# A change to a kernel

A Trainium2 kernel in Tile. Each change is traced through the code before it is run; then its result is given, and at the end why.

## The inputs

From the reference program:

~~~python
D_MODEL = 1024
BATCH = 1
SEQ = 1024
DEPTH = 2
CHUNK = 64
CONV_W = 4
D_FF = 4 * D_MODEL
NORM_EPS = 1e-6
L2_EPS = 1e-6
MIX_W = D_MODEL // 2
MIX_OUT = 2 * MIX_W
GDN_HEADS = 4
GDN_DK = MIX_W // GDN_HEADS
GDN_DV = MIX_W // GDN_HEADS
GLA_HEADS = 4
GLA_DK = MIX_W // (2 * GLA_HEADS)
GLA_DV = MIX_W // GLA_HEADS
GLA_GATE_RANK = 16
GLA_TAU = 16.0
GLA_LOG_GATE_MIN = -1.0
SSD_HEADS = 8
SSD_P = MIX_W // SSD_HEADS
SSD_GROUPS = 2
SSD_STATE = 128
RWKV_HEADS = 8
RWKV_DK = MIX_W // RWKV_HEADS
RWKV_W_RANK = 64
RWKV_A_RANK = 64
RWKV_G_RANK = 128
RWKV_GN_EPS = 64e-5
N_EVEN = (DEPTH + 1) // 2
N_ODD = DEPTH // 2
A_QK = GDN_HEADS * GDN_DK
A_V = GDN_HEADS * GDN_DV
A_QKV = 2 * A_QK + A_V
B_QK = GLA_HEADS * GLA_DK
B_V = GLA_HEADS * GLA_DV
EVEN_SPLITS = (A_QKV, A_V, GDN_HEADS, GDN_HEADS, B_QK, B_QK, B_V, B_V, GLA_GATE_RANK)
EVEN_IN = sum(EVEN_SPLITS)
C_X = SSD_HEADS * SSD_P
C_BC = SSD_GROUPS * SSD_STATE
C_XBC = C_X + 2 * C_BC
D_HK = RWKV_HEADS * RWKV_DK
~~~

The reference program's inputs, by name, type and shape:

~~~text
x: float32 [1, 1024, 1024]
norm_mix_w: float32 [2, 1024]
norm_mlp_w: float32 [2, 1024]
mlp_w1: float32 [2, 1024, 4096]
mlp_w2: float32 [2, 4096, 1024]
final_norm_w: float32 [1024]
even_w_in: float32 [1, 1024, 3608]
gdn_conv_w: float32 [1, 4, 1536]
gdn_a_log: float32 [1, 4]
gdn_dt_bias: float32 [1, 4]
gdn_norm_w: float32 [1, 128]
gla_gate_w2: float32 [1, 16, 256]
gla_gate_b: float32 [1, 256]
gla_norm_w: float32 [1, 128]
even_w_out: float32 [1, 1024, 1024]
odd_w_in: float32 [1, 1024, 3336]
ssd_conv_w: float32 [1, 4, 1024]
ssd_conv_b: float32 [1, 1024]
ssd_dt_bias: float32 [1, 8]
ssd_a_log: float32 [1, 8]
ssd_d: float32 [1, 8]
ssd_norm_w: float32 [1, 512]
rwkv_mu: float32 [1, 1792]
rwkv_w0: float32 [1, 512]
rwkv_w2: float32 [1, 64, 512]
rwkv_a0: float32 [1, 512]
rwkv_a2: float32 [1, 64, 512]
rwkv_g2: float32 [1, 128, 512]
rwkv_k_k: float32 [1, 512]
rwkv_k_a: float32 [1, 512]
rwkv_r_k: float32 [1, 8, 64]
rwkv_gn_w: float32 [1, 512]
rwkv_gn_b: float32 [1, 512]
odd_w_out: float32 [1, 1024, 1024]
~~~

## The kernel

This version passes the check below. Parts that the changes do not touch are left out, as marked.

~~~python
from collections import deque
from contextlib import ExitStack, contextmanager
import concourse.bass as bass
import concourse.tile as tile
from concourse import mybir
from concourse.masks import make_identity
FP32 = mybir.dt.float32
F32R = mybir.dt.float32r
BF16 = mybir.dt.bfloat16
AF = mybir.ActivationFunctionType
ALU = mybir.AluOpType
AX = mybir.AxisListType
MULT, ADD, SUB = ALU.mult, ALU.add, ALU.subtract
PSUM = bass.MemoryType.PSUM
DRAM = bass.MemoryType.DRAM
SEQ, D, FF = 1024, 1024, 4096
NT = SEQ // 128
# ... lines 18 to 24 left out
def heads(t, n):
    return t.rearrange("p (h d) -> p h d", h=n)
class Trunk:
    def __init__(self, ctx, tc, io):
        self.tc, self.nc, self.io = tc, tc.nc, io
        pool = lambda name, bufs, **kw: ctx.enter_context(tc.tile_pool(name=name, bufs=bufs, **kw))
        self.const = pool("const", 1)
        self.hn = pool("hn", 4)
# ... lines 33 to 43 left out
        self.tasks, self.pace, self.acc = [], 1, 0
        self.steps = 0
        self.consts()
    def scope(self, ctx, cls, **bufs):
        self.pools[cls] = (ctx.enter_context(self.tc.tile_pool(name="t" + cls, bufs=1)), bufs)
# ... lines 49 to 54 left out
    def urgent(self):
        return self.tc.high_priority(offset=self.tc.cur_priority)
    def name(self, s):
        self.n += 1
        return f"{s}_{self.n}"
    def scratch(self, kind, n, s, dt=FP32, cls=None):
        cls = cls or self.cls
        pool, bufs = self.pools[cls]
        return pool.tile([128, n], dt, tag=kind + cls, name=self.name(s), bufs=bufs[kind])
    def s2(self, s="s", dt=FP32, cls=None):
        return self.scratch("full", 512, s, dt, cls)
    def h2(self, s="h"):
        return self.scratch("half", 256, s)
    def l2(self, s="l"):
# ... lines 69 to 73 left out
    def pd(self):
        return self.psd.tile([128, 512], FP32, tag="pd", name=self.name("pd"))
    def pt(self):
        return self.pst.tile([128, 512], FP32, tag="pt", name=self.name("pt"))
    def pm(self):
        return self.psm.tile([128, 512], FP32, tag="pm", name=self.name("pm"))
# ... lines 80 to 82 left out
        for _ in range(len(self.pend) if n is None else n):
# ... lines 84 to 109 left out
    def dram(self, name, shape):
        return self.dr.tile(shape, FP32, tag=name, name=name)
    def load(self, out, in_, **kw):
        self.nc.sync.dma_start(out=out, in_=in_, **kw)
    store = load
# ... lines 115 to 119 left out
    def act(self, out, in_, func, **kw):
        self.nc.scalar.activation(out=out, in_=in_, func=func, **kw)
    def cp(self, out, in_):
        self.nc.scalar.copy(out=out, in_=in_)
    def vcp(self, out, in_):
        self.nc.vector.tensor_copy(out=out, in_=in_)
    def tt(self, out, a, b, op=MULT, eng=None):
        (eng or self.nc.vector).tensor_tensor(out=out, in0=a, in1=b, op=op)
    def ts(self, out, a, s1, op0, s2=None, op1=None, eng=None):
        kw = {} if op1 is None else {"op1": op1}
        (eng or self.nc.vector).tensor_scalar(out=out, in0=a, scalar1=s1, scalar2=s2, op0=op0, **kw)
    def stt(self, out, a, s, b, op0=MULT, op1=MULT):
        self.nc.vector.scalar_tensor_tensor(out=out, in0=a, scalar=s, in1=b, op0=op0, op1=op1)
# ... lines 133 to 154 left out
    def split(self, hi, lo, src):
        self.cp(hi, src)
        self.tt(lo, src, hi, SUB)
    def piece(self, cols, k0, nk, width, wcol=None):
        st = self.w.tile([128, 560], FP32, tag="wst", name=self.name("wst"), bufs=3)
        v = st[:, 0:nk * width].rearrange("p (k c) -> p k c", k=nk)
        at = 0
        for ap, c0, n in cols:
            self.load(v[:, :, at:at + n], ap[k0 * 128:(k0 + nk) * 128, c0:c0 + n].rearrange("(k p) c -> p k c", p=128))
            at += n
        hi = self.w.tile([128, 560], F32R, tag="whi", name=self.name("whi"))
        lo = self.w.tile([128, 560], F32R, tag="wlo", name=self.name("wlo"))
        with self.urgent():
            if wcol is not None:
                self.tt(v, v, wcol[:, k0:k0 + nk].rearrange("p (k a) -> p k a", a=1).broadcast_to([128, nk, width]), eng=self.nc.gpsimd)
            self.split(hi[:, 0:nk * width], lo[:, 0:nk * width], st[:, 0:nk * width])
        sh = lambda t: t[:, 0:nk * width].rearrange("p (k c) -> p k c", k=nk)
        return sh(hi), sh(lo)
    def feature_tiles(self, W, tiles, hnT, wcol=None):
        w = [[self.piece([(W, c0, 128)], k0, 4, 128, wcol) for k0 in (0, 4)] for c0, _ in tiles]
        for half in range(2):
            hh, hl = hnT[half]
            for pieces, (_, evac) in zip(w, tiles):
                n = len(self.pend)
                ps = self.pd()
                for k in range(8):
                    hi, lo = (t[:, k % 4, :] for t in pieces[k // 4])
# ... lines 182 to 191 left out
    def token_piece(self, cols, width, hnT, evac, halves=(0, 1), mid=None, w=None):
        w = w or self.token_weights(cols, width)
        for half in halves:
# ... lines 195 to 197 left out
            for tt in range(4):
                n = len(self.pend)
                sl = slice(tt * 128, tt * 128 + 128)
                ps = self.pd()[:, 0:width]
                for k in range(8):
                    hi, lo = (t[:, k % 2, :] for t in w[k // 2])
# ... lines 204 to 209 left out
    def hn_half(self):
        return [self.hn.tile([128, 8, 512], F32R, tag="hn", name=self.name("hn")) for _ in range(2)]
    def hn_tiles(self):
        return [self.hn_half() for _ in range(2)]
    def transpose_split(self, halves, dst, t, scale=(None, None), bank=None):
        hh, hl = dst
        sl = slice((t % 4) * 128, (t % 4) * 128 + 128)
        for q in range(2):
# ... lines 218 to 222 left out
            hi, lo, sc = hh[:, 4 * q:4 * q + 4, sl], hl[:, 4 * q:4 * q + 4, sl], scale[q]
# ... lines 224 to 251 left out
    def normed(self, halves, w, share=True, later=None):
        y = [self.s2("y") for _ in range(2)]
        ws = self.halves(w)
        if share:
            self.tt(y[1], halves[1], ws[1], eng=self.nc.gpsimd)
        r = self.rms(halves)
        def scaled():
            self.stt(y[0], halves[0], r, ws[0])
            if share:
                self.act(y[1], y[1], AF.Identity, scale=r)
            else:
                self.stt(y[1], halves[1], r, ws[1])
            return y
        if later is None:
            return scaled()
        self.later(lambda: later(scaled()))
# ... lines 268 to 276 left out
        ps = self.pt()
# ... lines 278 to 286 left out
        keep[key] = k
# ... lines 288 to 294 left out
    def conv_silu2(self, half, ps, cw, ft, keep, bias=None):
        y = self.s2("cy")
        kw = {} if bias is None else {"bias": bias}
        self.act(y, ps, AF.Identity, scale=cw[:, 3, ft:ft + 1], **kw)
# ... lines 299 to 305 left out
        ps = self.pt()
# ... lines 307 to 312 left out
        self.act(th, ps, AF.Tanh, scale=0.5)
# ... lines 314 to 335 left out
    def decay_rows(self, a, n, d_rows):
        w = 8 * n
        fl = lambda t: t.rearrange("p c h -> p (c h)")
        ps = self.pt()
# ... lines 340 to 347 left out
        rows = self.s2("gr")
# ... lines 349 to 355 left out
    def lanes_inverse(self, dN, dU, L, P, eng=None):
# ... lines 357 to 367 left out
    def even_consts(self):
        io, c = self.io, self.const
# ... lines 370 to 392 left out
    def even(self, hnT, d_o, tail):
        nc, io, tc = self.nc, self.io, self.tc
        gp = nc.gpsimd
        W = io["even_w_in"][0]
        with ExitStack() as ctx:
# ... lines 398 to 411 left out
            R = mk(130, name="glaR")
# ... lines 413 to 453 left out
            def gla_gates():
                us, es = [], []
                for q in range(4):
                    pt = self.pt()
# ... lines 458 to 475 left out
            keep = {}
            def qkv_evac(ft):
                kind, h = ft // 4, ft % 4
                def f(half, ps):
# ... lines 480 to 483 left out
                    def turned():
                        pt = self.transpose4(y)
# ... lines 486 to 531 left out
            def gram(c):
                qk = load_qk(c)
                rows = self.l2("gcr")
# ... lines 535 to 555 left out
            def level(c, out):
                U = Ns.pop(c)
# ... lines 558 to 602 left out
            def chain(c, own, out):
                qk = load_qk(c)
                rows = slice(c * 128, c * 128 + 128)
# ... lines 606 to 611 left out
                U, S, gs = own[0], state["S"], (0, 1)
# ... lines 613 to 633 left out
                x2, xd = hd(self.s2("x2")), hd(self.s2("xd"))
# ... lines 635 to 657 left out
            def output(c, qs, x2, A):
                rows = slice(c * 128, c * 128 + 128)
# ... lines 660 to 677 left out
            def grams():
                parts = [gram(c) for c in range(8)]
# ... lines 680 to 685 left out
            def delta():
# ... lines 687 to 696 left out
                for c in range(8):
# ... lines 698 to 701 left out
                    parts = [chains[c], last] + levels[c + 1:c + 2]
# ... lines 703 to 710 left out
            def gla(c):
                rows = slice(c * 128, c * 128 + 128)
# ... lines 713 to 740 left out
                if c < 7:
                    pt = self.pt()[:, 0:256]
# ... lines 743 to 746 left out
                S = gstate["S"]
# ... lines 748 to 782 left out
            def glas():
                parts = [gla(c) for c in range(8)]
# ... lines 785 to 816 left out
            done = {}
# ... lines 818 to 829 left out
    def odd_consts(self):
        nc, io, c = self.nc, self.io, self.const
        gp = nc.gpsimd
# ... lines 833 to 847 left out
        for hh in range(2):
            rs = slice(64 * hh, 64 * hh + 64)
# ... lines 850 to 853 left out
        for rs in (slice(0, 64), slice(64, 128)):
            gp.tensor_tensor(out=self.r_mask[rs, 0:64], in0=self.le[rs, rs], in1=self.ident[rs, rs], op=SUB)
            gp.tensor_copy(out=self.r_mask[rs, 64:128], in_=self.le[rs, rs])
        self.s_nA = self.bc_row(c, io["ssd_a_log"][0], 8, "s_nA")
        self.act(self.s_nA, self.s_nA, AF.Exp)
        self.s_dtb = self.bc_row(c, io["ssd_dt_bias"][0], 8, "s_dtb")
        self.s_dq = self.bc_row(c, io["ssd_d"][0], 8, "s_dq")
        self.ts(self.s_dq, self.s_dq, 0.25, MULT)
    def odd(self, hnT, d_o, tail):
        nc, io, tc = self.nc, self.io, self.tc
        gp = nc.gpsimd
        W = io["odd_w_in"][0]
        with ExitStack() as ctx:
            P = ctx.enter_context(tc.tile_pool(name="odd", bufs=1))
            self.pace = 7
            self.scope(ctx, "c", half=4, lv=6, q=4)
            d_rec = self.dram("d_rec", [4, 2, 128, 8, 4, 128])
            d_v = self.dram("d_rv", [SEQ, 512])
            d_g = self.dram("d_g", [SEQ, 512])
            d_y = self.dram("d_y", [SEQ, 512])
            d_x = self.dram("d_x", [SEQ, 512])
            d_b = self.dram("d_b", [SEQ, 256])
            d_z = self.dram("d_z", [SEQ, 512])
            d_bc = self.dram("d_bc", [8, 128, 2, 2, 128])
            d_ac = self.dram("d_ac", [64, 128])
            d_N = self.dram("d_Nr", [2, 2, 4, 2, 8, 1024])
            d_U = self.dram("d_Ur", [2, 2, 4, 2, 8, 1024])
# ... lines 881 to 887 left out
            keep = {}
            def mixed(y, half, ps, i):
                self.act(y, ps, AF.Identity, scale=omu[:, i:i + 1])
                self.taps(y, ps, self.carry(half, ps, 1, keep, i), [mu[:, 0, i:i + 1]])
                return y
            Q = ExitStack()
            prep = Q.enter_context(tc.tile_pool(name="prep", bufs=1))
# ... lines 895 to 897 left out
            lo, hi = slice(0, 64), slice(64, 128)
            self.load(w2a2[lo], io["rwkv_w2"][0])
            self.load(w2a2[hi], io["rwkv_a2"][0])
            gp.memset(runs, 1.0)
            gp.memset(runs[:, 0:512:64], 0.0)
            pq = lambda s: prep.tile([128, 512], FP32, tag="pq", name=self.name(s), bufs=11)
            sg = [pq("sg") for _ in range(2)]
            g2 = pq("rg2")
            self.load(g2, io["rwkv_g2"][0])
            def wa_evac(half, ps):
                y = mixed(twxa[:, half * 512:half * 512 + 512], half, ps, 12)
                self.act(y[lo], y[lo], AF.Tanh)
            def xg_evac(half, ps):
# ... lines 911 to 913 left out
                def gates():
                    for t in range(4):
                        pg = self.pt()
# ... lines 917 to 920 left out
                        self.store(d_g[r0:r0 + 128], gt)
# ... lines 922 to 925 left out
            rs = lambda o: slice(64 * o, 64 * o + 64)
            def keys_receptance(p):
                g, q = p // 2, p % 2
                ab = lambda s: prep.tile([128, 8, 128], FP32, tag="ab", name=self.name(s), bufs=3)
                v = {}
                def k_evac(half, ps):
# ... lines 932 to 935 left out
                    self.act(sq, kk, AF.Square)
                    cs = slice(half * 512, half * 512 + 512)
                    pu = self.pm() if p < 2 else self.pt()
                    self.mm(pu, w2a2[lo, p * 128:p * 128 + 128], twxa[lo, cs])
                    u = self.s2("u")
                    self.act(u, pu, AF.Tanh, scale=0.5, bias=self.r_w0[:, 0, p:p + 1])
                    self.ts(u, u, 1.0, ADD, eng=gp)
# ... lines 943 to 949 left out
                    def norms():
                        pn = self.pt()
# ... lines 952 to 957 left out
                        self.cp(c8(rx), cols3(rn, 64))
# ... lines 959 to 963 left out
                def r_evac(half, ps):
                    yk, kk, eP, eN = v.pop(half)
                    yr = mixed(pq("yr"), half, ps, p)
                    pa = self.pm() if p < 2 else self.pt()
                    self.mm(pa, w2a2[hi, p * 128:p * 128 + 128], twxa[hi, half * 512:half * 512 + 512])
                    th = pq("th")
                    self.act(th, pa, AF.Tanh, scale=0.5, bias=self.r_a0[:, 0, p:p + 1])
                    def rows():
# ... lines 972 to 974 left out
                        self.stt(ar[:, :, 1:64], k8[:, :, 1:64], -1.0, p8[:, :, 0:63])
                        self.ts(ar[:, :, 0:1], k8[:, :, 0:1], -1.0, MULT)
                        self.store(d_rec[2 * half:2 * half + 2, g, :, q].rearrange("b p c i -> p b (c i)"), ar.rearrange("p (b c) i -> p b (c i)", b=2))
                        self.stt(kk, th, 1.0, kk, ADD, MULT)
                        self.act(th, th, AF.Identity, scale=self.r_kah[:, p:p + 1], bias=self.r_kaq[:, p:p + 1])
                        self.tt(th, th, yk)
                        self.stt(bk[:, :, 0:64], k8, 0.5, n8)
                        self.tt(bk[:, :, 64:128], c8(th), n8)
                        self.tt(th, th, yr, eng=gp)
                        def ends():
                            self.tt(bk, bk, cols3(eC[:, p, half * 8:half * 8 + 8], 128), eng=gp)
# ... lines 986 to 992 left out
                    def grams(ar, bk, j):
                        G = prep.tile([128, 2, 4, 128], FP32, tag="G", name=self.name("G"), bufs=2)
                        pg = [heads(self.pt(), 4) for _ in range(2)]
# ... lines 996 to 1001 left out
                        self.store(d_rec[b, g, :, 4 + 2 * q:6 + 2 * q].rearrange("p o c i -> p (o c i)"), G.rearrange("p o c i -> p (o c i)"))
                        for k in range(2):
                            s = slice(32 * k, 32 * k + 32)
                            self.store(d_N[g, k, b, q].rearrange("x (j i) -> j x i", j=32), G.rearrange("p o c i -> p (o c) i")[s, :, s])
                    def updates(bk):
                        for j in range(2):
                            pu = heads(self.pt(), 4)
                            for i in range(4):
                                self.tr(pu[:, i], bk[:, 4 * j + i, :])
                            bt = heads(self.s2("bt"), 4)
                            self.cp(bt, pu)
                            self.store(d_rec[2 * half + j, g, :, 2 + q], bt)
                    def shares():
                        pb = self.pt()
                        for j in range(4):
                            self.mm(pb[:, 2 * j:2 * j + 2], th[:, j * 128:j * 128 + 128], self.rk2[:, p, :])
                        self.cp(bonus[:, half * 4:half * 4 + 4, 2 * p:2 * p + 2], pb[:, 0:8].rearrange("p (j h) -> p j h", h=2))
                    self.later(lambda: self.later(rows))
                self.feature_tiles(W, [(2056 + p * 128, k_evac), (1544 + p * 128, r_evac)], hnT)
            def values(p):
                def v_evac(half, ps):
                    y = mixed(self.s2("my"), half, ps, 8 + p)
                    def turned():
                        pv = self.transpose4(y)
                        vt = self.s2("vt")
                        self.cp(vt, pv)
                        self.store(d_v[half * 512:half * 512 + 512, p * 128:p * 128 + 128].rearrange("(c p) d -> p c d", p=128),
# ... lines 1029 to 1037 left out
            def xbc_evac(ft):
                def f(half, ps):
                    y = self.conv_silu2(half, ps, self.s_cw, ft, keep, bias=self.s_cb[:, 0, ft:ft + 1])
                    if ft >= 4:
                        kind, gg = (ft - 4) // 2, ft % 2
                        self.store(d_bc[half * 4:half * 4 + 4, :, gg, kind, :].rearrange("c f t -> f c t"), y.rearrange("p (c t) -> p c t", c=4))
                    def turned():
                        pt = self.transpose4(y)
                        xt = self.s2("xt")
                        self.cp(xt, pt)
                        dst = d_x[:, ft * 128:ft * 128 + 128] if ft < 4 else d_b[:, (ft - 4) * 128:(ft - 4) * 128 + 128]
                        self.store(dst[half * 512:half * 512 + 512].rearrange("(c p) d -> p c d", p=128), xt.rearrange("p (c d) -> p c d", c=4))
# ... lines 1050 to 1052 left out
            a, b = slice(0, 32), slice(32, 64)
            h4 = lambda t: heads(t, 4)
            h2 = lambda t: heads(t, 2)
            hds = [(o, q) for o in range(2) for q in range(2)]
            pairs = lambda g: slice(2 * g, 2 * g + 2)
# ... lines 1058 to 1060 left out
            def pre(g, c, out):
                R = heads(self.big(), 8)
                self.load(R, d_rec[c // 4, g, :, :, c % 4])
                G = R[:, 4:8]
                U = G[0:64, :, 0:64]
                for k, s in enumerate((a, b)):
                    self.load(U[s, :, s], d_U[g, k, c // 4].rearrange("q (o c) n -> c (q o) n", o=2)[c % 4].rearrange("h (j i) -> j h i", j=32))
                uv = h4(self.scratch("lv", 256, "uv"))
                self.load(uv[hi], d_v[c * 64:c * 64 + 64, g * 256:g * 256 + 256].rearrange("t (h d) -> t h d", h=4))
                yield
                T, Z = h4(self.scratch("q", 128, "T")), h4(self.scratch("q", 128, "Z"))
                nc.vector.transpose(out=T[a], in_=U[a, :, a])
                yield
                pz = h4(self.pm()[:, 0:128])
                for h in range(4):
                    self.mm(pz[b, h], G[a, h, b], T[a, h])
                self.cp(Z[b], pz[b])
                yield
                pu = h4(self.pm()[:, 0:128])
                for h in range(4):
                    self.mm(pu[a, h], Z[b, h], U[b, h, b])
                self.cp(U[a, :, b], pu[a])
                yield
                pw, w = h4(self.pm()[:, 0:256]), h4(self.scratch("lv", 256, "w"))
                for o, q in hds:
                    self.mm(pw[lo, 2 * q + o], G[hi, 2 * q + o, lo], uv[hi, 2 * q + o])
                self.cp(w[lo], pw[lo])
                out.extend((R[:, 0:2], R[:, 2:4], G, uv, w))
            def chain(g, c, ar, bt, G, uv, w):
                U = G[0:64, :, 0:64]
                S, Sn = Qs[g][c % 2], Qs[g][(c + 1) % 2]
                r = w
                if c:
                    pa = self.pm()[:, 0:256]
                    for q in range(2):
                        self.mm(h2(pa)[:, q], ar[:, q, :], S[:, q])
                    r = h4(self.h2("r"))
                    self.tt(r[lo], h4(pa)[lo], w[lo], ADD)
                    if c < 15:
                        qe = h2(self.h2("qe"))
                        self.tt(qe, S, eC[:, pairs(g), c:c + 1].broadcast_to([128, 2, 128]))
                yield
                pu = h4(self.pm()[:, 0:256])
                for o, q in hds:
                    self.mm(pu[lo, 2 * q + o], U[:, 2 * q + o], r[lo, 2 * q + o])
                self.cp(uv[lo], pu[lo])
                y = w
                if c:
                    self.cp(y[hi], h4(pa)[hi])
                yield
                if c < 15:
                    pp = h2(self.pm()[:, 0:256])
# ... lines 1113 to 1120 left out
                py = h4(self.pm()[:, 0:256])
                for o, q in hds:
                    self.mm(py[hi, 2 * q + o], G[:, 2 * q + o, hi], uv[:, 2 * q + o])
                if c:
                    self.tt(y[hi], y[hi], py[hi], ADD)
                else:
                    self.vcp(y[hi], py[hi])
                self.store(d_y[c * 64:c * 64 + 64, g * 256:g * 256 + 256], y[hi])
            def rwkv():
                order = [(g, c) for g in range(2) for c in range(16)]
                own = [[] for _ in order]
                pres = [pre(g, c, own[16 * g + c]) for g, c in order]
                def ahead(i):
                    if i < 32:
                        next(pres[i])
# ... lines 1136 to 1138 left out
                for _ in pres[0]:
                    yield
                ahead(1)
                for i, (g, c) in enumerate(order):
                    while i == 14 and 1 not in begun:
                        yield
                    ahead(i + 2)
                    parts = [chain(g, c, *own[i])] + pres[i + 1:i + 2]
                    for _ in range(3):
                        for p in parts:
                            next(p, None)
# ... lines 1150 to 1154 left out
            def post(g, t):
                rs, cs = slice(t * 128, t * 128 + 128), slice(g * 256, g * 256 + 256)
                y, v, z = self.lh("py"), self.lh("pv"), self.lh("pg")
                self.load(y, d_y[rs, cs])
                self.load(v, d_v[rs, cs])
                self.load(z, d_g[rs, cs])
# ... lines 1161 to 1164 left out
                self.tt(h4(y), h4(y), b4(m), SUB)
                sq = self.h2("sq")
                self.act(sq, y, AF.Square)
# ... lines 1168 to 1171 left out
                self.tt(y, y, gnw[:, cs], eng=gp)
                self.tt(h4(v), h4(v), b4(bonus[:, t, 4 * g:4 * g + 4]), eng=gp)
                self.tt(v, v, gnb[:, cs], ADD, eng=gp)
                self.tt(y, y, v, ADD)
                self.tt(y, y, z)
                self.store(d_o[rs, 512 + g * 256:768 + g * 256], y)
# ... lines 1178 to 1180 left out
            def scalars():
# ... lines 1182 to 1184 left out
                self.stt(la, dt, -1.0, bc8(self.s_nA), MULT, MULT)
                self.ts(flat(dt), flat(dt), 0.5, MULT)
                st.update(dt=dt, la=la, eac=eac)
            def sums():
# ... lines 1189 to 1192 left out
                st.update(ngc=gc, eg=eg)
            bank = lambda: self.pm() if (1, 7) in scanned else self.pt()
            def ssd_pre(g, c, out):
                dt, eg = st["dt"], st["eg"]
                n, ts_, hs = slice(c * 128, c * 128 + 128), slice(g * 256, g * 256 + 256), slice(4 * g, 4 * g + 4)
                bc, x, bt = h2(self.lh("bc")), h4(self.lh("sx")), self.scratch("ldq", 128, "sb")
                self.load(bc, d_bc[c, :, g])
                self.load(x, d_x[n, ts_].rearrange("t (h d) -> t h d", h=4))
# ... lines 1201 to 1205 left out
                xdt, y, xdd = (h4(self.h2(n)) for n in ("xdt", "y", "xdd"))
                self.tt(xdt, x, b4(dt[:, c, hs]), eng=gp)
                self.tt(y, x, b4(self.s_dq[:, hs]), eng=gp)
                if c < 7:
                    self.tt(xdd, xdt, b4(eg[:, 1, c, hs]), eng=gp)
# ... lines 1211 to 1221 left out
                out.extend((bc, y, bt, xdd))
            def ssd(g, c, bc, y, bt, xdd):
                eg, eac, S = st["eg"], st["eac"], st.get(g)
                n, ts_, hs = slice(c * 128, c * 128 + 128), slice(g * 256, g * 256 + 256), slice(4 * g, 4 * g + 4)
                fl = lambda t: t.rearrange("p h d -> p (h d)")
                if c < 7:
                    ps = bank()[:, 0:256]
                    self.mm(ps, bt, fl(xdd))
                    Sn = P.tile([128, 256], FP32, tag="sS", name=self.name("sS"), bufs=4)
                    if c:
                        self.tt(h4(Sn), h4(S), b4(eg[:, 2, c, hs]), eng=gp)
# ... lines 1233 to 1236 left out
                if c:
                    pi = bank()[:, 0:256]
                    self.mm(pi, bc[:, 1, :], S)
                    yi = h4(self.h2("yi"))
# ... lines 1241 to 1245 left out
                f, f2, sq = self.small(1, "f"), self.small(1, "f"), self.h2("sq")
                self.act(sq, fl(y), AF.Square, accum_out=f)
# ... lines 1248 to 1250 left out
                self.store(d_o[n, ts_], fl(y))
                done[1, g, c] = self.steps
            def ssd_scan(g):
                own = [[] for _ in range(8)]
                pres = [ssd_pre(g, c, own[c]) for c in range(8)]
                ahead = lambda c: next(pres[c], None) if c < 8 else None
# ... lines 1257 to 1262 left out
                for c in range(8):
                    ahead(c + 2)
                    ahead(c + 1)
                    ssd(g, c, *own[c])
# ... lines 1267 to 1270 left out
            done, scanned, begun = {}, set(), set()
            dtr = mk(8, 8, name="dtr")
            def post_p(g, t):
                with self.core("p"):
                    post(g, t)
                done[0, g, t] = self.steps
# ... lines 1277 to 1296 left out
            begun.add(1)
            Q.close()
            self.scope(ctx, "s", full=3, half=10, q=3, ld=4, ldh=9, ldq=3, sm=10)
            post_pool = ctx.enter_context(tc.tile_pool(name="post", bufs=1))
            gnw = self.bc_row(post_pool, io["rwkv_gn_w"][0], 512, "gnw")
            gnb = self.bc_row(post_pool, io["rwkv_gn_b"][0], 512, "gnb")
            self.scope(ctx, "p", half=1, ldh=5, sm=5)
            self.spawn(posts(), "p", 4, 12)
            self.token_piece([(W, 0, 256), (W, 1536, 8)], 264, hnT, z_evac(0, True))
            with self.core("s"):
                scalars()
            for g in range(2):
                feats(4 + g, 6 + g)
                if g == 0:
                    with self.core("s"):
                        sums()
                feats(2 * g, 2 * g + 1)
                self.flush()
                self.spawn(ssd_scan(g), "s", 2)
            ready = lambda t: all(done.get((k, g, t), 1 << 30) + 4 <= self.steps for k in range(2) for g in range(2))
            self.token_piece([(W, 256, 256)], 256, hnT, z_evac(256, False),
                             mid=lambda: self.spawn(tail.feed(0, 4, ready), "s", 1, 0))
            self.spawn(tail.feed(1, 4, ready), "s", 1, 0)
            while len(self.oT) < 2 or (0, 1, 7) not in done:
                self.step()
            with self.core("s"):
                tail.products(0, self.big)
            self.drain()
    def halves(self, h):
        return [h[:, 0:512], h[:, 512:1024]]
    def seven(self, ps, wt, x, n, start, sl=slice(None)):
        for k in range(n):
            for j, (l, r) in enumerate(((0, 0), (0, 1), (1, 0))):
                self.nc.tensor.matmul(out=ps, lhsT=wt[l][:, k, sl], rhs=x[r][:, k, :], start=start and k + j == 0,
                                      stop=k + j == n + 1, skip_group_check=True)
    def right_factors(self, U, hT):
        hi, lo = hT
# ... lines 1334 to 1342 stand in the diff
        ps = []
        for q in range(2):
            p = self.pt()
            for i in range(4):
# ... lines 1347 to 1429 stand in the diff
        keep(5, s1)
# ... lines 1431 to 1475 stand in the diff
                self.tt(v, v, ps[tt], ADD)
        for b in range(4):
# ... lines 1478 to 1492 stand in the diff
                elif i == 7:
                    src = quads(1, 1), quads(0, 1)
                else:
                    src = quads(1, 0), quad["x"]
                out = quads(0, 1) if i == 7 else quad["x"]
                for j in range(0, 4, 2):
                    self.tt(out[:, j:j + 2], src[0][:, j:j + 2], src[1][:, j:j + 2], SUB, eng=self.nc.gpsimd)
                return out
# ... lines 1501 to 1511 stand in the diff
                new = i in (1, 2, 5)
                if b == 3 and i == 4:
                    done(0, h)
                    for tt in range(4):
                        self.seven(ps[tt], l, r, 4, new, slice(tt * 128, tt * 128 + 128))
                else:
                    for k in range(4):
                        for tt in range(4):
                            sl = slice(tt * 128, tt * 128 + 128)
                            for q, (x, y) in enumerate(((0, 0), (0, 1), (1, 0))):
                                self.nc.tensor.matmul(out=ps[tt], lhsT=l[x][:, k, sl], rhs=r[y][:, k, :], start=new and k + q == 0,
                                                      stop=k + q == 5, skip_group_check=True)
                add(*{1: (0, 0), 2: (0, 0), 5: (1, 1), 6: (0, 1), 3: (0, 1), 7: (1, 1), 4: (1, 0)}[i], ps)
        done(1, h)
def first(K, pool, src, hnT, ap, d_gate):
    K.junk = pool.tile([128, 512], BF16, name="junk")
    x = []
    def load(t):
        hv = [K.l2("x") for _ in range(2)]
        for q in range(2):
            K.load(hv[q], src[t * 128:t * 128 + 128, q * 512:q * 512 + 512])
        x.append(hv)
    ready = deque()
    def norm(t):
        ready.append((K.normed(x[t], w, t % 2), hnT[t // 4], t))
    def turn():
        K.transpose_split(*ready.popleft())
    load(0)
    w = K.bc_row(pool, ap, D, "wmix0")
    load(1)
    norm(0)
    load(2)
    norm(1)
    weights = K.even_weights()
    load(3)
# ... lines 1547 to 1550 left out
    def rest():
# ... lines 1552 to 1555 left out
        for t in range(4, NT):
# ... lines 1557 to 1563 left out
    K.pace = 5
    K.spawn(rest(), "f")
    K.even_first(hnT, d_gate, weights)
    K.junk = None
class Tail:
    def __init__(self, K, d_o, W, d_res, h, scale, gate, done, begin):
        self.K, self.d_o, self.W, self.d_res, self.h, self.scale, self.gate, self.done = K, d_o, W, d_res, h, scale, gate, done
        self.begin = begin
        K.oT = []
    def feed(self, half, lag, ready):
        K = self.K
        oT, todo = K.hn_half(), deque(range(4 * half, 4 * half + 4))
        loaded, gated = deque(), deque()
        while todo or loaded or gated:
            if gated and gated[0][0] <= K.steps:
                _, t, o = gated.popleft()
                K.transpose_split(o, oT, t, self.scale(), bank=K.pm)
            elif loaded and loaded[0][0] <= K.steps:
                _, t, o, z = loaded.popleft()
                for q, zq in enumerate(z):
                    K.tt(o[q], o[q], zq, eng=K.nc.gpsimd)
                gated.append((K.steps + (2 if z else 0), t, o))
            elif todo and len(loaded) + len(gated) < 2 and ready(todo[0]):
                t, o, z = todo.popleft(), [], []
                rows = slice(t * 128, t * 128 + 128)
                for q in range(2):
                    for l, src in ((o, self.d_o), (z, self.gate)):
                        if src is not None:
                            l.append(K.l2("ol") if l is o else K.s2("zl"))
                            K.load(l[-1], src[rows, q * 512:q * 512 + 512])
                loaded.append((K.steps + lag, t, o, z))
            yield
        K.oT.append(oT)
    def products(self, half, tiles):
        K, h = self.K, self.h
        if not half:
            self.begin()
        for t in range(4 * half, 4 * half + 4):
            h.append(tiles())
            K.load(h[t], self.d_res[t * 128:t * 128 + 128])
        for c0 in range(0, 1024, 256):
            def evac(t, ps):
                K.tt(h[t][:, c0:c0 + 256], h[t][:, c0:c0 + 256], ps, ADD)
                if c0 == 768:
                    K.later(lambda: self.done(t))
            K.token_piece([(self.W, c0, 256)], 256, K.oT, evac, halves=(half,))
def build(ctx, tc, io, out):
    K = Trunk(ctx, tc, io)
    x = io["x"][0]
# ... lines 1613 to 1618 stand in the diff
        K.scope(xs, "l", ld=10)
        nx = xs.enter_context(tc.tile_pool(name="nx", bufs=1))
        first(K, nx, x, hnT, io["norm_mix_w"][0], d_gate)
    rows = lambda t: slice(t * 128, t * 128 + 128)
    for layer in range(2):
        with ExitStack() as ls:
# ... lines 1625 to 1645 stand in the diff
                K.even(hnT, d_o, tail)
# ... lines 1647 to 1659 stand in the diff
                for t in range(4 * half, 4 * half + 4):
                    y = K.normed(K.halves(h[t]), wn, t % 2)
                    if layer == 0:
                        K.store(d_h[rows(t)], h[t])
                        if len(hn) <= half:
                            hn.append(K.hn_half())
                        K.transpose_split(y, hn[half], t)
# ... lines 1667 to 1674 stand in the diff
        'odd_w_in', 'ssd_conv_w', 'ssd_conv_b', 'ssd_dt_bias', 'ssd_a_log', 'ssd_d', 'ssd_norm_w', 'rwkv_mu',
        'rwkv_w0', 'rwkv_w2', 'rwkv_a0', 'rwkv_a2', 'rwkv_g2', 'rwkv_k_k', 'rwkv_k_a', 'rwkv_r_k', 'rwkv_gn_w',
        'rwkv_gn_b', 'odd_w_out']
_OUTS = [((1, 1024, 1024), 'float32')]
def kernel(**inputs):
    import numpy as _np
    import concourse.bacc as _bacc
    import concourse.tile as _tile
    from concourse import mybir as _mybir
    from concourse.bass_utils import run_bass_kernel_spmd as _run
    nc = _bacc.Bacc("TRN2", target_bir_lowering=False, num_devices=1)
    arrays, io = {}, {}
    for name in _INS:
        a = _np.ascontiguousarray(inputs[name])
        arrays[f"in_{name}_dram"] = a
        io[name] = nc.dram_tensor(f"in_{name}_dram", a.shape, _mybir.dt.from_np(a.dtype), kind="ExternalInput").ap()
    outs = []
    for i, (shape, dtype) in enumerate(_OUTS):
        dt = _mybir.dt.from_np(_np.dtype(dtype))
        outs.append(nc.dram_tensor(f"out_{i}_dram", shape, dt, kind="ExternalOutput").ap())
    with _tile.TileContext(nc) as tc, ExitStack() as ctx:
        build(ctx, tc, io, outs[0][0])
    r = _run(nc, [arrays], core_ids=[0])
    got = tuple(r.results[0][f"out_{i}_dram"] for i in range(len(_OUTS)))
    return got[0]
~~~

## The check

Each version is built for the chip and then run in the instruction-level simulator with its race detector on. The run must end, and the outputs must be finite and agree with the reference within bounds. A version can fail by a data race, a semaphore race, a deadlock, NaN or inf, wrong values, a read of memory that it has not written, or a refusal by the build. The simulator fills memory that was never written with NaN and refuses most reads of bytes that still belong to an earlier tile. Tile gives a tile its slot at its first write; tiles of one tag take their slots in the order in which the code first writes them, while other ready work may be reordered; a deadlock over slots is found when the kernel is built.

## Change 1, to the kernel above

~~~diff
--- before.py
+++ after.py
@@ -1334,9 +1334,9 @@
         own = [self.hn.tile([128, 8, 512], F32R, tag="hn", name=self.name("hn")) for _ in range(2)]
         own += [U.tile([128, 8, 512], F32R, name=self.name("rf")) for _ in range(3)]
         pair = lambda t: (t[:, 0:4], t[:, 4:8])
-        return {1: (hi[:, 0:4], lo[:, 0:4]), 2: (hi[:, 4:8], lo[:, 4:8]), 3: pair(own[0]), 5: pair(own[1]),
-                6: pair(own[2]), 7: pair(own[3]), 4: pair(own[4])}
-    def second_half(self, R, y, B, j):
+        return {1: (hi[:, 0:4], lo[:, 0:4]), 2: (hi[:, 4:8], lo[:, 4:8]), 5: pair(own[0]), 6: pair(own[1]),
+                3: pair(own[2]), 7: pair(own[3]), 4: pair(own[4])}
+    def second_half(self, y, B, j):
         gp = self.nc.gpsimd
         sl = slice(j * 128, j * 128 + 128)
         v3 = lambda t: t.rearrange("p (k t) -> p k t", k=4)
@@ -1347,83 +1347,92 @@
                 js = slice(i * 128, i * 128 + 128)
                 self.tr(p[:, js], y[q][:, js])
             ps.append(v3(p))
-        first = [v3(R.tile([128, 512], FP32, tag="raw", name=self.name("raw"), bufs=4)) for _ in range(2)]
-        for q, x in enumerate(first):
-            hi, lo = B[1 + q]
-            self.tt(x, hi[:, :, sl], lo[:, :, sl], ADD, eng=gp)
+        b12, t1, t2, t3 = (v3(t) for _ in range(2) for t in self.halves(self.big()))
+        (h1, l1), (h2, l2) = ((t[:, :, sl] for t in B[i]) for i in (1, 2))
         def put(i, x):
             hi, lo = B[i]
             self.cp(hi[:, :, sl], x)
             self.tt(lo[:, :, sl], x, hi[:, :, sl], SUB)
-        b12, t1, t2, t3 = (v3(t) for _ in range(2) for t in self.halves(self.big()))
         self.cp(b12, ps[0])
+        self.tt(t3, ps[1], b12, SUB)
+        self.tt(t1, b12, h1, SUB, eng=gp)
+        self.tt(t1, t1, l1, SUB, eng=gp)
         put(3, ps[1])
-        self.tt(t1, b12, first[0], SUB, eng=gp)
-        self.tt(t3, ps[1], b12, SUB)
-        put(7, t3)
+        yield
         self.tt(t2, ps[1], t1, SUB)
         put(5, t1)
+        yield
         put(6, t2)
-        self.tt(t2, first[1], t2, SUB)
+        self.tt(t2, h2, t2, SUB)
+        self.tt(t2, t2, l2, ADD)
+        yield
+        put(7, t3)
         put(4, t2)
-    def up_group(self, O, W1, g, B, d_s):
+    def factor(self, x):
+        hi, lo = (heads(self.w.tile([128, 560], F32R, tag=n, name=self.name(n))[:, 0:512], 4) for n in ("whi", "wlo"))
+        with self.urgent():
+            self.cp(hi, x)
+            self.tt(lo, x, hi, SUB)
+        return hi, lo
+    def relu2(self, x):
+        self.act(x, x, AF.Relu)
+        self.act(x, x, AF.Square)
+    def up_first(self, O, W1, g, B, d_s, d_x):
+        raw = heads(self.big(), 8)
+        self.load(raw, W1[:, g * 256:g * 256 + 128].rearrange("(k p) c -> p k c", p=128))
+        yield
+        a = self.pm()
+        self.seven(a, self.factor(raw[:, 0:4]), B[1], 4, True)
+        x1, h11 = (O.tile([128, 512], FP32, tag="x", name=self.name("x"), bufs=4) for _ in range(2))
+        self.cp(x1, a)
+        self.store(d_x[g], x1)
+        yield
+        b = self.pd()
+        self.seven(b, self.factor(raw[:, 4:8]), B[2], 4, True)
+        self.tt(h11, x1, b, ADD)
+        self.relu2(h11)
+        self.store(d_s[0, g], h11)
+    def up_rest(self, O, W1, g, B, d_s, d_x):
         gp = self.nc.gpsimd
         raw = []
         for k in range(2):
-            t = self.big().rearrange("p (k c) -> p k c", k=4)
+            t = heads(self.big(), 4)
             self.load(t, W1[k * 512:k * 512 + 512, g * 256:g * 256 + 256].rearrange("(k p) c -> p k c", p=128))
             raw.append(t)
+        o2 = lambda s: O.tile([128, 512], FP32, tag="o", name=self.name(s), bufs=12)
+        x1, h11 = o2("x1"), o2("h11")
+        self.load(x1, d_x[g])
+        self.load(h11, d_s[0, g])
         yield
         (a11, a21), (a12, a22) = ((t[:, :, 0:128], t[:, :, 128:256]) for t in raw)
-        o2 = lambda s: O.tile([128, 512], FP32, tag="o", name=self.name(s), bufs=12)
-        v3 = lambda t: t.rearrange("p (k c) -> p k c", k=4)
-        s = {i: v3(self.s2("ws")) for i in (5, 6, 7, 3)}
+        s = {i: heads(self.s2("ws"), 4) for i in (5, 6, 7, 3)}
         self.tt(s[5], a21, a22, ADD, eng=gp)
         self.tt(s[6], s[5], a11, SUB, eng=gp)
         self.tt(s[3], a12, s[6], SUB, eng=gp)
         self.tt(s[7], a11, a21, SUB, eng=gp)
-        s.update({1: a11, 2: a12, 4: a22})
-        def piece(i):
-            hi, lo = (v3(self.w.tile([128, 560], F32R, tag=n, name=self.name(n))[:, 0:512]) for n in ("whi", "wlo"))
-            with self.urgent():
-                self.cp(hi, s[i])
-                self.tt(lo, s[i], hi, SUB)
-            return hi, lo
-        def relu2(x):
-            self.stt(x, x, 0.0, x, ALU.max, MULT)
-            return x
+        s[4] = a22
         def keep(i, x):
             self.store(d_s[i - 1, g], x)
+        c = self.pt()
+        self.seven(c, self.factor(s[5]), B[5], 4, True)
+        h22 = o2("h22")
+        self.tt(h22, x1, c, ADD)
+        yield
         a = self.pm()
-        self.seven(a, piece(1), B[1], 4, True)
-        x1 = o2("x1")
-        self.cp(x1, a)
+        self.seven(a, self.factor(s[6]), B[6], 4, True)
+        h21 = o2("h21")
+        self.tt(h21, x1, a, ADD)
         yield
-        b = self.pd()
-        self.seven(b, piece(2), B[2], 4, True)
-        self.tt(x1, x1, b, ADD)
-        h11 = relu2(x1)
-        keep(1, h11)
-        yield
-        c = self.pt()
-        self.seven(c, piece(5), B[5], 4, True)
-        x5 = o2("x5")
-        self.cp(x5, c)
-        yield
-        self.seven(a, piece(6), B[6], 4, False)
-        x2 = o2("x2")
-        self.cp(x2, a)
-        yield
-        self.seven(c, piece(3), B[3], 4, False)
-        self.tt(x2, x2, c, ADD)
-        h21 = relu2(x2)
+        self.seven(c, self.factor(s[3]), B[3], 4, False)
+        self.tt(h21, h21, c, ADD)
+        self.relu2(h21)
         s3 = o2("s3")
         self.tt(s3, h11, h21, SUB)
         keep(7, s3)
         yield
-        self.seven(a, piece(7), B[7], 4, False)
-        self.tt(x5, x5, a, ADD)
-        h22 = relu2(x5)
+        self.seven(a, self.factor(s[7]), B[7], 4, False)
+        self.tt(h22, h22, a, ADD)
+        self.relu2(h22)
         keep(4, h22)
         s1, s2 = o2("s1"), o2("s2")
         self.tt(s1, h21, h22, ADD)
@@ -1431,45 +1440,75 @@
         self.tt(s2, s1, h11, SUB)
         keep(6, s2)
         yield
-        self.seven(a, piece(4), B[4], 4, False)
-        h12 = o2("h12")
-        self.act(h12, a, AF.Relu)
-        self.tt(h12, h12, h12)
-        keep(2, h12)
+        self.seven(a, self.factor(s[4]), B[4], 4, False)
+        self.tt(x1, x1, a, ADD)
+        self.relu2(x1)
+        keep(2, x1)
         s4 = o2("s4")
-        self.tt(s4, h12, s2, SUB)
+        self.tt(s4, x1, s2, SUB)
         keep(3, s4)
-    def up(self, O, W1, B, d_s):
-        parts = [self.up_group(O, W1, g, B, d_s) for g in range(16)]
+    def up_start(self, O, W1, B, d_s, d_x, turning):
+        parts = [self.up_first(O, W1, g, B, d_s, d_x) for g in range(16)]
+        next(parts[0])
+        for g in range(16):
+            if g < 15:
+                next(parts[g + 1])
+            next(parts[g])
+            next(turning, None)
+            next(parts[g], None)
+            next(turning, None)
+        for _ in turning:
+            pass
+    def up(self, O, W1, B, d_s, d_x, begin):
+        parts = [self.up_rest(O, W1, g, B, d_s, d_x) for g in range(16)]
         next(parts[0])
         next(parts[0])
         for g in range(16):
             if g < 15:
                 next(parts[g + 1])
-            for _ in range(5):
+            if g in (8, 9):
+                next(begin)
+            for _ in range(3):
                 next(parts[g])
             if g < 15:
                 next(parts[g + 1])
+            else:
+                next(begin, None)
             for _ in parts[g]:
                 pass
-    def down(self, M, W2, d_s, d_h, done):
+    def down_rows(self, W2):
+        return W2.rearrange("(b j z p) c -> b z p j c", b=4, j=4, z=2, p=128)
+    def down_split(self, src, urgent=True):
+        t = self.hn.tile([128, 8, 512], F32R, tag="hn", name=self.name("hn"))
+        with self.urgent() if urgent else ExitStack():
+            for j in range(0, 4, 2):
+                self.cp(t[:, j:j + 2], src[:, j:j + 2])
+                self.tt(t[:, 4 + j:6 + j], src[:, j:j + 2], t[:, j:j + 2], SUB)
+        return t[:, 0:4], t[:, 4:8]
+    def down_start(self, W2, d_s, out):
+        t = self.hn.tile([128, 8, 512], FP32, tag="hn", name=self.name("hn"))
+        for q, src in enumerate((d_s[0, 0:4].rearrange("j p t -> p j t"), self.down_rows(W2)[0, 0][:, :, 0:512])):
+            for j in range(0, 4, 2):
+                self.load(t[:, 4 * q + j:4 * q + j + 2], src[:, j:j + 2])
+        yield
+        out.append(self.down_split(t[:, 0:4], False))
+        yield
+        out.append(self.down_split(t[:, 4:8]))
+    def down(self, M, W2, d_s, d_h, begun, done):
         h = []
         for t in range(NT):
-            h.append(self.big() if t < 4 else M.tile([128, D], FP32, tag="acc", name=self.name("acc"), bufs=4))
-        rows = W2.rearrange("(b j z p) c -> b z p j c", b=4, j=4, z=2, p=128)
+            h.append(self.big() if t < 4 else M[2].tile([128, D], FP32, tag="acc", name=self.name("acc"), bufs=4))
+        rows = self.down_rows(W2)
         order = (1, 2, 5, 6, 3, 7, 4)
-        def raw(tag, bufs, src):
-            t = M.tile([128, 4, 512], FP32, tag=tag, name=self.name(tag), bufs=bufs)
+        def raw(m, src):
+            t = fresh(m)
             for j in range(0, 4, 2):
                 self.load(t[:, j:j + 2], src[:, j:j + 2])
             return t
-        def split(src):
-            t = self.hn.tile([128, 8, 512], F32R, tag="hn", name=self.name("hn"))
-            with self.urgent():
-                for j in range(0, 4, 2):
-                    self.cp(t[:, j:j + 2], src[:, j:j + 2])
-                    self.tt(t[:, 4 + j:6 + j], src[:, j:j + 2], t[:, j:j + 2], SUB)
-            return t[:, 0:4], t[:, 4:8]
+        def fresh(m):
+            tag, bufs = (("sr", 2), ("w2", 5))[m]
+            return M[m].tile([128, 4, 512], FP32, tag=tag, name=self.name(tag), bufs=bufs)
+        split = self.down_split
         def add(half, c, ps):
             for tt in range(4):
                 v = h[4 * half + tt][:, c * 512:c * 512 + 512]
@@ -1478,15 +1517,15 @@
             quad = {}
             def quads(z, c):
                 if (z, c) not in quad:
-                    quad[z, c] = raw("w2", 5, rows[b, z][:, :, c * 512:c * 512 + 512])
+                    quad[z, c] = raw(1, rows[b, z][:, :, c * 512:c * 512 + 512])
                 return quad[z, c]
             def left(i):
-                return raw("sr", 2, d_s[i - 1, 4 * b:4 * b + 4].rearrange("j p t -> p j t"))
+                return raw(0, d_s[i - 1, 4 * b:4 * b + 4].rearrange("j p t -> p j t"))
             def right(i):
                 if i in (1, 2, 3):
                     return quads(*((0, 0), (1, 0), (1, 1))[i - 1])
                 if i == 5:
-                    quad["x"] = M.tile([128, 4, 512], FP32, tag="w2", name=self.name("w2"), bufs=5)
+                    quad["x"] = fresh(1)
                     src = quads(0, 1), quads(0, 0)
                 elif i == 6:
                     src = quads(1, 1), quad["x"]
@@ -1501,11 +1540,19 @@
             a = [self.pm() for _ in range(4)]
             c = None
             for n, i in enumerate(order):
-                l = split(left(i))
-                r = split(right(i))
                 if not b and not n:
-                    for t in range(NT):
-                        self.load(h[t], d_h[t * 128:t * 128 + 128])
+                    l, r = begun
+                    early = left(2), right(2)
+                    for half, q in ((0, 0), (1, 1), (0, 1), (1, 0)):
+                        for t in range(4 * half, 4 * half + 4):
+                            cs = slice(q * 512, q * 512 + 512)
+                            self.load(h[t][:, cs], d_h[t * 128:t * 128 + 128, cs])
+                        if not half and not q:
+                            quads(0, 0), quads(0, 1)
+                elif not b and n == 1:
+                    l, r = (split(x) for x in early)
+                else:
+                    l, r = split(left(i)), split(right(i))
                 if i in (2, 5):
                     c = [self.pd(), self.pd(), self.pt(), self.pt()]
                 ps = c if i in (2, 5, 3) else a
@@ -1613,6 +1660,7 @@
     d_h = K.dram("d_h", [SEQ, D])
     d_m = K.dram("d_m", [SEQ, D])
     d_s = K.dram("d_s", [7, 16, 128, 512])
+    d_x = K.dram("d_x", [16, 128, 512])
     d_gate = K.dram("d_gate", [SEQ, D])
     hnT = K.hn_tiles()
     with ExitStack() as xs:
@@ -1625,21 +1673,30 @@
             HH = ls.enter_context(tc.tile_pool(name=f"hh{layer}", bufs=1))
             K.big = lambda: HH.tile([128, D], FP32, tag="hh", name=K.name("hh"), bufs=4)
             d_o = K.dram(f"d_o{layer}", [SEQ, D])
-            h, hT, wm, B, second = [], [], [], {}, []
+            h, hT, wm, B, work = [], [], [], {}, deque()
             norm = lambda ap: K.bc_row(K.const, ap, D, K.name("n4w"), tag="n4")
             def turn(t):
                 was, K.cls = K.cls, "f"
                 K.store(d_m[rows(t)], h[t])
-                y = K.normed(K.halves(h[t]), wm[0], t % 2)
                 if t < 4:
+                    y = K.normed(K.halves(h[t]), wm[0], t % 2)
                     if not hT:
                         hT.extend(K.hn_half())
                     K.transpose_split(y, hT, t)
                 else:
-                    if not B:
-                        B.update(K.right_factors(second[0], hT))
-                    K.second_half(second[1], y, B, t - 4)
+                    work.append(t)
                 K.cls = was
+            def turning(U):
+                B.update(K.right_factors(U, hT))
+                y = K.normed(K.halves(h[4]), wm[0], False)
+                yield
+                for t in range(4, NT):
+                    now = y
+                    yield
+                    for i, _ in enumerate(K.second_half(now, B, t - 4)):
+                        if i == 1 and t < 7:
+                            y = K.normed(K.halves(h[t + 1]), wm[0], t % 2 == 0)
+                        yield
             begin = lambda: wm.append(norm(io["norm_mlp_w"][layer]))
             if layer == 0:
                 tail = Tail(K, d_o, io["even_w_out"][0], x, h, lambda: (K.nwa[:, 0], K.nwb[:, 0]), d_gate, turn, begin)
@@ -1647,13 +1704,15 @@
             else:
                 tail = Tail(K, d_o, io["odd_w_out"][0], d_h, h, lambda: (K.nws[:, 0], None), None, turn, begin)
                 K.odd(hnT, d_o, tail)
+            W1, W2 = io["mlp_w1"][layer], io["mlp_w2"][layer]
             with tc.tile_pool(name=f"up{layer}", bufs=1) as U:
                 with tc.tile_pool(name=f"res{layer}", bufs=1) as R:
-                    second.extend((U, R))
                     tail.products(1, lambda: R.tile([128, D], FP32, tag="res", name=K.name("res"), bufs=4))
                     K.flush()
+                    K.up_start(R, W1, {1: (hT[0][:, 0:4], hT[1][:, 0:4]), 2: (hT[0][:, 4:8], hT[1][:, 4:8])}, d_s, d_x, turning(U))
+                begun = []
                 with tc.tile_pool(name=f"out{layer}", bufs=1) as O:
-                    K.up(O, io["mlp_w1"][layer], B, d_s)
+                    K.up(O, W1, B, d_s, d_x, K.down_start(W2, d_s, begun))
             wn = norm(io["norm_mix_w"][1] if layer == 0 else io["final_norm_w"])
             hn = []
             def done(half, h):
@@ -1667,8 +1726,9 @@
                     else:
                         for q in range(2):
                             K.store(out[rows(t), q * 512:q * 512 + 512], y[q])
-            with tc.tile_pool(name=f"down{layer}", bufs=1) as M:
-                K.down(M, io["mlp_w2"][layer], d_s, d_m, done)
+            with ExitStack() as ms:
+                M = [ms.enter_context(tc.tile_pool(name=f"{n}{layer}", bufs=1)) for n in ("sr", "w2", "acc")]
+                K.down(M, W2, d_s, d_m, begun, done)
             hnT = hn
 _INS = ['x', 'norm_mix_w', 'norm_mlp_w', 'mlp_w1', 'mlp_w2', 'final_norm_w', 'even_w_in', 'gdn_conv_w',
         'gdn_a_log', 'gdn_dt_bias', 'gdn_norm_w', 'gla_gate_w2', 'gla_gate_b', 'gla_norm_w', 'even_w_out',
~~~

### Trace

1. Hunks in order.
- `right_factors`: keys 5, 6 take the two "hn" tiles; 3, 7, 4 take the `U` tiles.
- `second_half`: now a generator; tag "raw" is gone; `b12, t1, t2, t3` use two "hh" tiles.
- `factor`, `relu2`: "whi"/"wlo" split; Relu and Square on ScalarE.
- `up_first`: one "hh" tile, tag "x" (4 slots, pool `R`), `pm`, `pd`, `d_x`, `d_s[0]`.
- `up_rest`: tags "hh", "o" and the "full" scratch tiles "ws"; banks `pt`, `pm`.
- `up_start`, `up`: new interleaving with `turning` and `begin`.
- `down_split`, `down_start`, `down`: "hn" tiles, three pools `M[0..2]`, early loads.
- `build`: `d_x`, `turn` defers t ≥ 4, `turning(U)`.

2. Algebra of `second_half`. Is each B factor unchanged? `t1 = b12 - h1 - l1` equals the old `b12 - first[0]`. `t2 = ps[1] - t1`, then `h2 - t2 + l2` equals the old `first[1] - t2`. `put(6, t2)` precedes the overwrite of `t2`. `t3` is written before `put(7, t3)`. `h1, l1, h2, l2` come from `hT`, written in `turn` for t < 4. GpSimd reads `b12` and `h1`, both SBUF; the `ps` operands stay on VectorE and ScalarE, one PSUM input each. The F32R input on GpSimd is read in place, with no cast by DMA. The factors match.

3. Algebra of `up_rest`. With P_i the product of factor i: `h22 = P1 + P5`; `h21 = P1 + P6`; `c` becomes P5 + P3, so `h21 = P1+P6+P5+P3`; `a` becomes P6 + P7, so `h22 = P1+P5+P6+P7`; `a` becomes P6+P7+P4, so `x1 = P1+P6+P7+P4`. All three equal the old sums. `x1` is overwritten only in the last step, and `d_x[g]` is stored before `h11` is formed in a separate tile. In `up_first`, `heads(big, 8)` gives [128, 8, 128]; k 0:4 is a11, k 4:8 is a12. Values agree.

4. PSUM groups. `a` and `c` each start with `True`. Does another tile take `c`'s bank between P5 and P3? Segments of `up_rest`: s0 loads, s1 P5, s2 P6, s3 P3, s4 P7, s5 P4. In `up`, trip g runs g+1.s0, g.s2–s4, g+1.s1, g.s5. The tile `c` stays live until s3, and two live tiles never share a bank. The Trainium skill, "PSUM — Partial Sum Buffer", allows a synchronised read of a partial sum inside a group. No group loses its bits.

5. Tag "hh" (4 slots) in `up_start`. Are earlier tiles released? In layer 0 and 1, `h[0..3]` are last read in `turn`, traced before `K.flush()`. `turning` yields twice, then three times per `second_half`, plus once per t: 1 + 4×4 = 17 yields, within 32 calls.
- g=0: raw0, raw1; `normed(h[4])`.
- g=1: raw2; t=4 first segment writes A4 (`b12`, `t1`) and B4 (`t3`); raw1 is read by `factor`. Live: raw2, A4, B4, at most raw1.
- g=2: raw3 waits for raw1, whose reads are already traced; A4's last read is `put(5, t1)`; B4 ends with `put(4, t2)`.
- g=3: raw4; A5, B5 are written after the parts[3] factor calls, when raw3 is free. Live: raw4, A5, B5.
- t=7 ends at g=8.
The peak is 4, and every wait points backwards.

6. Tags "pt" and "full" in `turning`. `ps[0], ps[1]` are both `pt`; the last read `self.tt(t2, ps[1], t1, SUB)` precedes the next transposes, and `up_first` uses only `pm` and `pd`. `normed` for t+1 is traced after the transposes that read `now`, so two "y" tiles suffice. `h[4..7]` live in `R`, which stays open through `up_start`. `B[1]`, `B[2]` are passed directly from `hT`. Nothing cycles here.

7. Tag "hn" (4 slots). Layer 0: `hnT` takes tiles 1–4, `oT` 5–8, `hT` 9–10, `own[0..1]` 11–12. `own[0]` is first written at `put(5)` and needs `oT[1]`, whose products are traced. `down_start` at g=8 writes raw `t` (13) into a slot of `hT`. Is `hT` dead by then? `up_rest` reads only keys 5, 6, 3, 7, 4, so `hT` ends with `up_start`. At g=9 the first split (14) takes the other slot. At g=15 the second split (15) needs `own[0]` or `own[1]`. `B[5]` is last read in 15.s1, traced in trip 14; `B[6]` in 15.s2, traced before `next(begin, None)`. The remap in the first hunk closes this: 15.s5 reads `B[4]` in `U`. The urgent copies wait only on matmuls whose own factors are traced earlier. In `down`, live are `l`, `r` and two free slots for n=1.

8. Reads in `down_start`. `d_s[0, 0:4]` is written by `up_first` g=0..3. Its source equals `left(1)` at b=0; the other equals `quads(0, 0)`. FP32 to FP32, 16 KiB, as the tag's size. `begun` holds two pairs after g=15, before `l, r = begun`.

9. Tag "o" (12 slots). Per group: x1, h11, h22, h21, s3, s1, s2, s4, eight tiles. At g+1.s0: g holds x1, h11, h22; g+1 adds two. At g.s5: x1, s2, s4 of g, three of g+1. The eight tiles of g and three of g+1 are eleven, so with twelve slots a write needs at most the slot of an earlier group's tile, with traced readers. "hh": raw of g lives until `factor(s[4])` in s5, and raw of g+2 is loaded after it. "ws": s5, s6, s3, s7 of g are all read by s4, before g+1.s1, so the peak is four where the old code needed the same four tiles together.

10. Tags "sr" and "w2" in `down`, b=0. `early` takes "sr" 1 and "w2" (1,0); then (0,0), (0,1); `quad["x"]` at i=5; (1,1) at i=6: five of five. i=7 writes into (0,1). At b=1, (0,0) takes a slot freed after i=5. `quads(0, 0), quads(0, 1)` only fill the cache. `h[t]` gets both column halves from the four (half, q) pairs; at most two of `h[0..3]` wait for the raw tiles of group 15. `d_m` rows are stored in `turn` for every t.

11. Space. Per partition `R` held 16 KiB "res" and 8 KiB "raw"; it now holds 16 KiB and 8 KiB "x". `O` stays 24 KiB. The `M` pools total 16 + 40 + 16 = 72 KiB as before, now opened after one another. No growth. The slot counts of `psm`, `psd`, `pst` and `w` are in lines left out; `factor` uses one "whi"/"wlo" pair at a time, consumed by the next `seven`.

12. Weighing. No wrong sum, unwritten read or slot cycle was found. The riskiest new access is the second `down_split` at g=15, taking an "hn" slot while group 15 is still running; `5: pair(own[0]), 6: pair(own[1])` closes it. Remaining risk: a slot deadlock from reordering around the urgent split, or a build refusal. The forecast is a pass.

Verdict before the run: it passes the check (chance of passing: 80 in 100).

### Result

The version passed the check. It also gave the right result on a Trainium2 chip.

## Why change 1 passed

A near version read memory that it had not written, or went out of bounds:

~~~text
RuntimeError: Attempt to read data for sbuf tensor hh_1818_9714 (id: 1438) accessed memory that's potentially conflicting with
  - hh_1725_9233 (line 1669, 
~~~

From that version to this one:

~~~diff
--- before.py
+++ after.py
@@ -1541,6 +1541,7 @@
             c = None
             for n, i in enumerate(order):
-                l, r = begun if not b and not n else (split(left(i)), split(right(i)))
-                if not b and n == 1:
+                if not b and not n:
+                    l, r = begun
+                    early = left(2), right(2)
                     for half, q in ((0, 0), (1, 1), (0, 1), (1, 0)):
                         for t in range(4 * half, 4 * half + 4):
@@ -1549,4 +1550,8 @@
                         if not half and not q:
                             quads(0, 0), quads(0, 1)
+                elif not b and n == 1:
+                    l, r = (split(x) for x in early)
+                else:
+                    l, r = split(left(i)), split(right(i))
                 if i in (2, 5):
                     c = [self.pd(), self.pd(), self.pt(), self.pt()]
~~~

The tightest place is the first trip of `down`. There i = 1 and `ps = a`, so the trip ends in `add(0, 0, ps)`, which reads and writes `h[0..3][:, 0:512]`. These four tiles come from `self.big()`, tag "hh" with `bufs=4`. The earlier users of those slots include the `raw` weight tiles of `up_rest`. The change keeps the loads `self.load(h[t][:, cs], d_h[...])` under `if not b and not n:`, so every half of every `h[t]` is written in program order before the first `add`.

The near version had the same loads under `if not b and n == 1:`, one trip too late. Its first `add` read `h[0..3]` before any write, while the bytes still belonged to an earlier "hh" tile. The message names two "hh" tiles, `hh_1818_9714` and `hh_1725_9233`: likely one of `h[0..3]` and an `up_rest` `raw` tile.

The rule comes from the code and the message: a read-modify-write accumulator needs its seed load traced before its first update. On a chip (not run), the late load would likely overwrite the first sum and drop the i = 1 product.

The trace in hindsight. Step 10 came closest: it counted the four (half, q) loads, but never set them against the first `add`. It named the "hn" split as the riskiest access instead.

Step 5 is false in places. "1 + 4×4 = 17 yields": the count is 1 + 4×(1+3) = 17, but "yields twice, then three ... plus once per t" describes 18. "t=7 ends at g=8" holds, at call 18. `put(5, t1)` is rightly named as A4's last read, but it is listed under g=2 and runs at call 4, in g=1. The g=3 line is false: A5 and B5 are written at call 7, between the two `factor` calls of `parts[3]`, so raw3 is still live. Four tiles are live there, not three, and the peak of 4 holds.

Steps 7 and 12 credit the remap too much: `B[4]` was in `U` before it, and the old "hn" keys 3 and 5 are also last read before `next(begin, None)`. Steps 4, 6, 9 and 11 rested on left-out slot counts for `pt`, `pm`, "full" and `w`. The pass settles the slot-deadlock and build doubts.

To carry over. When loads that seed an accumulator tile are moved between trips of a loop, find the first trip that updates the tile in place and check that the load's condition fires on or before that trip.
